# Rescheduling the FFN up-projection prologue: DRAM spill of the first-half results, prefetched operand sums, post-mixer gain folded into PSUM evacuation

A Trainium2 kernel in Tile, reviewed for correctness before it was run.

## The reference

~~~python
import jax, jax.numpy as jnp
from jax import lax
import numpy as np
D_MODEL = 2048
BATCH = 1
SEQ = 512
DEPTH = 1
CHUNK = 64
N_META = 16
HEAD_DIM = 128
D_ATTN = D_MODEL // 2
ATTN_HEADS = D_ATTN // HEAD_DIM
POOL_WINDOWS = (2, 4, 8, 16)
N_POOL_GROUPS = len(POOL_WINDOWS)
D_POOL = D_MODEL // 2
POOL_GROUP_DIM = D_POOL // N_POOL_GROUPS
D_FF = 11 * D_MODEL // 4
CONV_WIDTH = 3
Q_BLOCK = 128
EPS = 1e-6
SPLIT_SIZES = (D_ATTN, D_ATTN, D_ATTN, ATTN_HEADS, D_POOL, D_MODEL, D_MODEL)
SPLIT_IDX = tuple(int(i) for i in np.cumsum(SPLIT_SIZES)[:-1])
D_IN = sum(SPLIT_SIZES)
F_OFF = 3 * D_ATTN
kernel_name = 'hybrid_fox_pool_convffn'
def rmsnorm(x, g):
    xf = x.astype(jnp.float32)
    y = xf * lax.rsqrt(jnp.mean(xf * xf, axis=-1, keepdims=True) + EPS)
    return (y * g.astype(jnp.float32)).astype(x.dtype)
def forgetting_attention(q, k, v, logf):
    B, L, H, Dh = q.shape
    n_blocks = -(-L // Q_BLOCK)
    Lp = n_blocks * Q_BLOCK
    pad = ((0, 0), (0, Lp - L), (0, 0), (0, 0))
    q = jnp.pad(q, pad)
    k = jnp.pad(k, pad)
    v = jnp.pad(v, pad)
    logf = jnp.pad(logf, ((0, 0), (0, Lp - L), (0, 0)))
    c = jnp.cumsum(logf, axis=1)
    c = jnp.transpose(c, (0, 2, 1))
    scale = HEAD_DIM ** -0.5
    pos = jnp.arange(Lp)
    outs = []
    for i in range(n_blocks):
        q0, q1 = i * Q_BLOCK, (i + 1) * Q_BLOCK
        qb = q[:, q0:q1]
        kb = k[:, :q1]
        vb = v[:, :q1]
        s = jnp.einsum('bqhd,bkhd->bhqk', qb, kb).astype(jnp.float32) * scale
        bias = c[:, :, q0:q1, None] - c[:, :, None, :q1]
        mask = pos[q0:q1, None] >= pos[None, :q1]
        s = jnp.where(mask[None, None], s + bias, -jnp.inf)
        p = jax.nn.softmax(s, axis=-1).astype(vb.dtype)
        outs.append(jnp.einsum('bhqk,bkhd->bqhd', p, vb))
    o = jnp.concatenate(outs, axis=1)[:, :L]
    return o.reshape(B, L, H * Dh)
def multiscale_pool(u, pool_w, pool_scale):
    B, L, _ = u.shape
    uf = u.astype(jnp.float32).reshape(B, L, N_POOL_GROUPS, POOL_GROUP_DIM)
    csum = jnp.cumsum(uf, axis=1)
    pos = jnp.arange(L)
    outs = []
    for g, w in enumerate(POOL_WINDOWS):
        cg = csum[:, :, g]
        prev = jnp.pad(cg[:, :L - w], ((0, 0), (w, 0), (0, 0)))
        cnt = jnp.minimum(pos + 1, w).astype(jnp.float32)[None, :, None]
        outs.append((cg - prev) / cnt - uf[:, :, g])
    d = jnp.stack(outs, axis=2).astype(u.dtype)
    y = jnp.einsum('blgc,gcd->blgd', d, pool_w).reshape(B, L, D_POOL)
    return y * pool_scale
def mixer_block(h, w_in, b_in, w_attn_o, pool_w, pool_scale, w_pool_o, w_out):
    B, L, _ = h.shape
    z = h @ w_in + b_in
    q, k, v, f_logit, u, g_attn, g_pool = jnp.split(z, SPLIT_IDX, axis=-1)
    q = q.reshape(B, L, ATTN_HEADS, HEAD_DIM)
    k = k.reshape(B, L, ATTN_HEADS, HEAD_DIM)
    v = v.reshape(B, L, ATTN_HEADS, HEAD_DIM)
    logf = jax.nn.log_sigmoid(f_logit.astype(jnp.float32))
    attn = forgetting_attention(q, k, v, logf)
    pool = multiscale_pool(u, pool_w, pool_scale)
    m = jax.nn.sigmoid(g_attn) * (attn @ w_attn_o) + jax.nn.sigmoid(g_pool) * (pool @ w_pool_o)
    return m @ w_out
def causal_dwconv(a, conv_w, conv_b):
    L = a.shape[1]
    ap = jnp.pad(a, ((0, 0), (CONV_WIDTH - 1, 0), (0, 0)))
    out = conv_b
    for j in range(CONV_WIDTH):
        out = out + ap[:, j:j + L] * conv_w[j]
    return out
def conv_ffn(h, w_up, conv_w, conv_b, w_down):
    a = causal_dwconv(h @ w_up, conv_w, conv_b)
    gate, val = jnp.split(a, 2, axis=-1)
    return (jax.nn.gelu(gate, approximate=True) * val) @ w_down
def setup_inputs(seed: int = 0) -> dict:
    key = jax.random.key(seed)
    ks = jax.random.split(key, 18)
    f32 = jnp.float32
    nrm = lambda k, shape, s: jax.random.normal(k, shape, f32) * s
    gain = lambda k, n: jnp.ones((DEPTH, n), f32) + nrm(k, (DEPTH, n), 0.02)
    b_in = nrm(ks[4], (DEPTH, D_IN), 0.02)
    f_bias = jax.random.uniform(ks[5], (DEPTH, ATTN_HEADS), f32, 1.0, 5.0)
    b_in = b_in.at[:, F_OFF:F_OFF + ATTN_HEADS].add(f_bias)
    return {
        'x': nrm(ks[0], (BATCH, SEQ, D_MODEL), 1.0),
        'meta_tokens': nrm(ks[1], (N_META, D_MODEL), 1.0),
        'mix_pre_g': gain(ks[2], D_MODEL),
        'w_in': nrm(ks[3], (DEPTH, D_MODEL, D_IN), D_MODEL ** -0.5),
        'b_in': b_in,
        'w_attn_o': nrm(ks[6], (DEPTH, D_ATTN, D_MODEL), D_ATTN ** -0.5),
        'pool_w': nrm(ks[7], (DEPTH, N_POOL_GROUPS, POOL_GROUP_DIM, POOL_GROUP_DIM), POOL_GROUP_DIM ** -0.5),
        'pool_scale': jnp.ones((DEPTH, D_POOL), f32) + nrm(ks[8], (DEPTH, D_POOL), 0.1),
        'w_pool_o': nrm(ks[9], (DEPTH, D_POOL, D_MODEL), D_POOL ** -0.5),
        'w_out': nrm(ks[10], (DEPTH, D_MODEL, D_MODEL), D_MODEL ** -0.5),
        'mix_post_g': gain(ks[11], D_MODEL),
        'ffn_pre_g': gain(ks[12], D_MODEL),
        'w_ffn_up': nrm(ks[13], (DEPTH, D_MODEL, 2 * D_FF), D_MODEL ** -0.5),
        'ffn_conv_w': nrm(ks[14], (DEPTH, CONV_WIDTH, 2 * D_FF), CONV_WIDTH ** -0.5),
        'ffn_conv_b': nrm(ks[15], (DEPTH, 2 * D_FF), 0.02),
        'w_ffn_down': nrm(ks[16], (DEPTH, D_FF, D_MODEL), D_FF ** -0.5),
        'ffn_post_g': gain(ks[17], D_MODEL),
    }
def reference(x, meta_tokens, mix_pre_g, w_in, b_in, w_attn_o, pool_w, pool_scale, w_pool_o,
              w_out, mix_post_g, ffn_pre_g, w_ffn_up, ffn_conv_w, ffn_conv_b, w_ffn_down,
              ffn_post_g):
    B = x.shape[0]
    meta = jnp.broadcast_to(meta_tokens.astype(x.dtype)[None], (B, N_META, D_MODEL))
    r = jnp.concatenate([meta, x], axis=1)
    for l in range(DEPTH):
        h = rmsnorm(r, mix_pre_g[l])
        mix = mixer_block(h, w_in[l], b_in[l], w_attn_o[l], pool_w[l], pool_scale[l],
                          w_pool_o[l], w_out[l])
        r = r + rmsnorm(mix, mix_post_g[l])
        h = rmsnorm(r, ffn_pre_g[l])
        ff = conv_ffn(h, w_ffn_up[l], ffn_conv_w[l], ffn_conv_b[l], w_ffn_down[l])
        r = r + rmsnorm(ff, ffn_post_g[l])
    return r[:, N_META:]
_drawn_inputs = setup_inputs
def setup_inputs(seed=0):
    import zlib
    import numpy as np
    out = dict(_drawn_inputs(seed))
    spreads = {}
    factors = {'mix_pre_g': 2.981,
     'mix_post_g': 3.519,
     'ffn_pre_g': 3.493,
     'ffn_conv_b': 3.475,
     'ffn_post_g': 4.884}
    for name, (base, spread) in spreads.items():
        noise = np.random.default_rng([zlib.crc32(name.encode()), seed]).standard_normal(out[name].shape)
        drawn = base * np.exp(spread * noise) if base else spread * noise
        out[name] = __import__('jax').numpy.asarray(drawn.astype(out[name].dtype))
    for name, factor in factors.items():
        out[name] = (out[name] * factor).astype(out[name].dtype)
    return out
~~~

## The kernel before

This version passed the check below.

~~~python
from contextlib import ExitStack
import concourse.bass as bass
import concourse.tile as tile
from concourse import mybir
from concourse._compat import with_exitstack
F32 = mybir.dt.float32
F32R = mybir.dt.float32r
AF = mybir.ActivationFunctionType
OP = mybir.AluOpType
AX = mybir.AxisListType
PSUM = bass.MemoryType.PSUM
DRAM = bass.MemoryType.DRAM
RAW, HI, LO = 6, 4, 4
LOOK = 3
NOUT = 6
P = 128
D = 2048
KT = D // P
META = 16
SEQ = 512
L = META + SEQ
T0 = META - 2
NT = L - T0
NA = 258
NB = 256
HB = T0 + NA
H2 = L - NA
H = 8
DFF = 5632
FT = DFF // P
GRP = 4
NG = FT // GRP
EPS = 1e-6
NF = 62
NSP = 10
NEG = -1e30
SCALE = P ** -0.5
C_BIN = 0
C_G = [64, 80, 96, 112]
C_W = 128
C_B = C_W + 3 * 88
C_PS = C_B + 88
C_BF = C_PS + 8
C_N = C_BF + 1
def f32(ap):
    return ap.bitcast(F32)
@with_exitstack
def block(ctx, tc, xT, win, wf, wao, wpw, wpo, wout, wup, wdn, consts, out):
    nc = tc.nc
    ctx.enter_context(tc.manual_schedule())
    act, dve, pool, pe = nc.scalar, nc.vector, nc.gpsimd, nc.tensor
    cp = ctx.enter_context(tc.tile_pool(name="const", bufs=1))
    fp = ctx.enter_context(tc.tile_pool(name="act", bufs=NF))
    wp = ctx.enter_context(tc.tile_pool(name="wts", bufs=2))
    sp = ctx.enter_context(tc.tile_pool(name="small", bufs=4))
    psum = ctx.enter_context(ExitStack())
    pp = psum.enter_context(tc.tile_pool(name="psum", bufs=2, space=PSUM))
    dp = ctx.enter_context(tc.tile_pool(name="dram", bufs=1, space=DRAM))
    def F(name, dt=F32, n=L):
        return fp.tile([P, n], dt, name=name, tag="F")
    def mm_ps(name):
        return pp.tile([P, 1024], F32, name=name, tag="mm", bufs=3)
    def s_ps(name):
        return banks[0].tile([P, 512], F32, name=name, tag="s", bufs=banks[1])
    banks = [pp, 2]
    cs = cp.tile([P, C_N], F32, name="cs")
    def col(i, n=1):
        return cs[:, i:i + n]
    order = []
    for h in range(H):
        order += [("in", h), ("in", 8 + h), ("in", 16 + h)]
    LAG = 4
    for i in range(16 + LAG):
        if i < 16:
            order.append(("in", 32 + i))
        if i >= LAG and (i - LAG) % 2 == 0:
            order.append(("ao", (i - LAG) // 2))
    order += [("in", 24 + j) for j in range(8)]
    LAG2 = 2
    for i in range(16 + LAG2):
        if i < 16:
            order.append(("in", 48 + i))
        if i == 0:
            order.append(("pw",))
        if i >= LAG2 and (i - LAG2) % 2 == 0:
            order.append(("po", (i - LAG2) // 2))
    out_steps = [(i, (0,)) for i in (0, 1)] + [(i, (0, 1)) for i in range(2, NOUT)]
    out_steps += [(i, (0,)) for i in range(NOUT, KT)] + [(i, (1,)) for i in (0, 1, *range(NOUT, KT))]
    order += [("out", i) for i, _ in out_steps]
    NH = 6
    ups = lambda f0, f1: [("up", s * FT + f) for f in range(f0, f1) for s in (0, 1)]
    order += ups(0, NH) * 2
    order += [("pair", f) for f in range(NH, FT)]
    order += [("dn", g, m) for g in range(NG) for m in range(4)]
    srcs = {
        "in": lambda m: win[m], "ao": lambda c: wao[c], "pw": lambda: wpw, "po": lambda c: wpo[c],
        "out": lambda m: wout[m], "up": lambda m: wup[m], "dn": lambda g, m: wdn[g, m],
    }
    loads, units, base = [], [], []
    for key in order:
        base.append(len(units))
        if key[0] == "pair":
            at0 = len(loads)
            for m in (key[1], FT + key[1]):
                loads += [(wup[m], 0), (wup[m], 1024)]
            units += [(i, at0) for i in ("11", "12", "S2", "S1", "S3", "S4", "22")]
        else:
            for c in (0, 1024):
                units.append(("", len(loads)))
                loads.append((srcs[key[0]](*key[1:]), c))
    raws, ready, sums = {}, {}, {}
    at = {"load": 0, "conv": 0, "use": 0, "live": 0}
    NU = len(units)
    NL = len(loads)
    def load_next():
        n = at["load"]
        if n < NL:
            src, c = loads[n]
            raw = wp.tile([P, 1024], F32, name="wraw", tag="wraw", bufs=RAW)
            nc.sync.dma_start(raw, src[:, c:c + 1024])
            raws[n] = raw
            at["load"] += 1
            at["live"] += 1
    def raw_of(n):
        while at["load"] <= n:
            load_next()
        return raws.get(n)
    def drop(n):
        del raws[n]
        at["live"] -= 1
    def load_ahead():
        while at["load"] < NL and at["live"] < RAW:
            load_next()
    def unit_source(kind, n):
        if kind == "":
            return raw_of(n), lambda: drop(n)
        a11, a12, a21, a22 = (raw_of(n + i) for i in range(4))
        if kind == "11":
            return a11, lambda: None
        if kind == "12":
            return a12, lambda: None
        if kind == "22":
            return a22, lambda: drop(n + 3)
        if kind == "S3":
            def done():
                drop(n + 2)
                dve.tensor_tensor(a12, a12, sums["s2"], op=OP.subtract)
            return a21, done
        if kind == "S4":
            return a12, lambda: drop(n + 1)
        if kind == "S1":
            def done():
                dve.tensor_tensor(a21, a11, a21, op=OP.subtract)
                drop(n)
            return sums["s1"], done
        s1, s2 = (wp.tile([P, 1024], F32, name="wsum", tag="wsum", bufs=2) for _ in range(2))
        sums.update(s1=s1, s2=s2)
        dve.tensor_tensor(s1, a21, a22, op=OP.add)
        dve.tensor_tensor(s2, s1, a11, op=OP.subtract)
        return s2, lambda: None
    def convert_next(copy=act.copy):
        n = at["conv"]
        if n < NU - 8:
            kind, first = units[n]
            raw, done = unit_source(kind, first)
            hi = wp.tile([P, 1024], F32R, name="whi", tag="whi", bufs=HI)
            lo = wp.tile([P, 1024], F32R, name="wlo", tag="wlo", bufs=LO)
            copy(hi, raw)
            dve.tensor_tensor(lo, raw, f32(hi), op=OP.subtract)
            ready[n] = (hi, lo)
            done()
            at["conv"] += 1
    def prepare(n):
        while at["conv"] < min(NU - 8, n):
            convert_next()
    def weights(*key, ahead=1):
        n = at["use"]
        assert order[n] == key, (order[n], key)
        at["use"] += 1
        u = base[n]
        prepare(u + 2 + (2 if ahead else -1))
        if ahead:
            load_ahead()
        def w(t):
            if t >= 8 and ahead:
                prepare(u + 5)
                load_ahead()
            c = P * (t % 8)
            hi, lo = ready[u + t // 8]
            return hi[:, c:c + P], lo[:, c:c + P]
        return w
    def pair_weights(f):
        n = at["use"]
        assert order[n] == ("pair", f), (order[n], f)
        at["use"] += 1
        u = base[n]
        def unit(i):
            prepare(u + i + 1 + LOOK)
            load_ahead()
            hi, lo = ready[u + i]
            return lambda k: (hi[:, P * k:P * (k + 1)], lo[:, P * k:P * (k + 1)])
        return unit
    def last_weights(i):
        at["quarter"] = at.get("quarter", 2 * NL - 16)
        while at["quarter"] < min(2 * NL, 2 * NL - 16 + i + 5):
            q = at["quarter"]
            raw = raw_of(q // 2)[:, 512 * (q % 2):512 * (q % 2 + 1)]
            hi, lo = F("dh", F32R, 512), F("dl", F32R, 512)
            split(raw, hi, lo)
            last_w.append((hi, lo))
            at["quarter"] += 1
            if q % 2:
                drop(q // 2)
            load_ahead()
        return last_w[i]
    last_w = []
    class Side:
        def __init__(self):
            self.gens, self.wait = [], 0.0
        def add(self, gen):
            self.gens.append(gen)
        def tick(self, us):
            if self.gens:
                self.wait -= us
            while self.gens and self.wait <= 0:
                try:
                    self.wait += next(self.gens[0])
                except StopIteration:
                    self.gens.pop(0)
        def finish(self):
            while self.gens:
                self.wait = 0.0
                self.tick(0.0)
    side = Side()
    def split(src, hi, lo):
        act.copy(hi, src)
        dve.tensor_tensor(lo, src, f32(hi), op=OP.subtract)
    def mm3(parts, nk, w, x, more=False):
        us = sum(3 * (xs.stop - xs.start) / 2330.0 for _, xs in parts)
        for k in range(nk):
            wh, wl = w(k)
            xh, xl = x(k)
            for j, (a, b) in enumerate(((wh, xh), (wh, xl), (wl, xh))):
                for po, xs in parts:
                    pe.matmul(po, a, b[:, xs], start=k == 0 and j == 0 and not more,
                              stop=k == nk - 1 and j == 2, skip_group_check=more)
            side.tick(us)
    ones = cp.tile([P, P], F32, name="ones")
    pool.memset(ones, 1.0)
    ident = cp.tile([P, P], F32, name="ident")
    pool.affine_select(ident, ones, [[1, P]], OP.is_equal, 0.0, base=0, channel_multiplier=-1)
    def rstd_from(accs, dst, n, ps=None):
        if ps is None:
            ps, c0 = s_ps("ps_rs"), 0
            parts = [(slice(0, n), slice(0, n))]
        else:
            c0, parts = 248, FULL
        for po, c in parts:
            for j, t in enumerate(accs):
                pe.matmul(ps[:, po], ones, t[:, c], start=j == 0, stop=j == len(accs) - 1)
        a, s = F("rs_a", n=n), F("rs_s", n=n)
        dve.tensor_scalar(a, ps[:, c0:c0 + n], 1.0 / D, EPS, op0=OP.mult, op1=OP.add)
        act.activation(s, a, AF.Sqrt)
        dve.reciprocal(dst, s)
        dve.tensor_tensor(s, a, dst, op=OP.mult)
        dve.scalar_tensor_tensor(s, s, -0.5, dst, op0=OP.mult, op1=OP.mult)
        dve.scalar_tensor_tensor(dst, s, 1.5, dst, op0=OP.add, op1=OP.mult)
    FULL = [(slice(248, 512), slice(0, 264)), (slice(512, 776), slice(264, 528))]
    TAIL = [(slice(254, 512), slice(T0, HB)), (slice(512, 768), slice(HB, L))]
    wfr = cp.tile([P, KT * H + KT], F32, name="wfr")
    xr = [F("xr") for _ in range(KT)]
    nc.sync.dma_start(wfr, wf)
    for k in range(KT):
        nc.sync.dma_start(xr[k], xT[k])
        if k in (1, 7, 13, 15):
            load_next()
        if k == 2:
            nc.sync.dma_start(cs, consts)
    warm = sp.tile([P, 1], F32, name="warm", bufs=1)
    dve.memset(warm, 0.0)
    act.activation(warm, warm, AF.Identity)
    wf_s2 = [wp.tile([P, 8, P], F32R, name="wf_s", tag="wlo", bufs=LO) for _ in range(2)]
    wfr3 = wfr[:, :KT * H].rearrange("p (k m) -> p k m", m=H)
    dve.memset(f32(wf_s2[0]), 0.0)
    pool.memset(f32(wf_s2[1]), 0.0)
    def split_f(t):
        src = wfr3[:, 8 * t:8 * t + 8]
        act.copy(wf_s2[t][:, :, 0:H], src)
        dve.tensor_tensor(wf_s2[t][:, :, 32:32 + H], src, f32(wf_s2[t][:, :, 0:H]), op=OP.subtract)
    xh = [F("xh", F32R) for _ in range(KT)]
    xl = [F("xl", F32R) for _ in range(KT)]
    xacc = [F("acc"), F("acc")]
    sq = {}
    def square_sum(k):
        if k >= 2:
            (pool if k % 2 else dve).tensor_tensor(xacc[k % 2], xacc[k % 2], sq.pop(k), op=OP.add)
    pf, pq = [s_ps("pf"), s_ps("pf")], mm_ps("pq")
    w_f = lambda k: wf_s2[k // 8][:, k % 8]
    w_q = None
    for k in range(KT):
        g = wfr[:, KT * H + k:KT * H + k + 1]
        if k == 0:
            split_f(0)
        act.activation(xh[k], xr[k], AF.Identity, scale=g)
        dve.scalar_tensor_tensor(xl[k], xr[k], g, f32(xh[k]), op0=OP.mult, op1=OP.subtract)
        if k == 1:
            w_q = weights("in", 0, ahead=0)
            split_f(1)
        if k < 2:
            act.activation(xacc[k], xr[k], AF.Square)
        else:
            sq[k] = F("sq")
            if k % 2:
                pool.tensor_tensor(sq[k], xr[k], xr[k], op=OP.mult)
            else:
                act.activation(sq[k], xr[k], AF.Square)
        if k >= 3:
            square_sum(k - 3)
        for j, b in enumerate((xh, xl)):
            for po, xs in zip(pf, (slice(0, 264), slice(264, L))):
                pe.matmul(po[:, :264], w_f(k), b[k][:, xs], start=k == 0 and j == 0, stop=k == KT - 1 and j == 1)
        for kk in ((), (0, 1))[k == 1] if k < 2 else (k,):
            for j, (a, b) in enumerate(((0, xh), (0, xl), (1, xh))):
                for po, xs in TAIL:
                    pe.matmul(pq[:, po], w_q(kk)[a], b[kk][:, xs], start=kk == 0 and j == 0,
                              stop=kk == KT - 1 and j == 2)
        if k == 7:
            convert_next()
    for k in range(KT - 3, KT):
        square_sum(k)
    pq = pq[:, 254:768]
    rstd = cp.tile([P, L], F32, name="rstd")
    c_dram = dp.tile([H, L], F32, name="c_dram")
    ccol = cp.tile([P, 4, H], F32, name="ccol")
    ccol2 = cp.tile([2, H], F32, name="ccol2")
    cmeta = cp.tile([2, H, META], F32, name="cmeta")
    def norm_x():
        dve.tensor_tensor(xacc[0], xacc[0], xacc[1], op=OP.add)
        yield 8.0
        rstd_from(xacc[:1], rstd, L, mm_ps("ps_rs"))
    def forget():
        fx, fa, fb, fc = (F(n)[:H] for n in ("fx", "fa", "fb", "fc"))
        for e in range(2):
            c = slice(264 * e, 264 * e + 264)
            act.copy(fa[:, c], pf[e][32:32 + H, :264])
            dve.tensor_tensor(fx[:, c], fa[:, c], pf[e][:H, :264], op=OP.add)
        dve.tensor_tensor(fx, fx, rstd[:H], op=OP.mult)
        act.activation(fx, fx, AF.Identity, bias=cs[:H, C_BF:C_BF + 1])
        act.activation(fa, fx, AF.Abs)
        yield 2.0
        act.activation(fa, fa, AF.Exp, scale=-1.0)
        dve.tensor_scalar(fb, fa, 1.0, None, op0=OP.add)
        act.activation(fc, fb, AF.Ln)
        yield 2.0
        dve.tensor_scalar(fb, fb, -1.0, None, op0=OP.add)
        dve.tensor_tensor(fa, fa, fb, op=OP.subtract)
        dve.tensor_tensor(fc, fc, fa, op=OP.add)
        dve.scalar_tensor_tensor(fx, fx, 0.0, fc, op0=OP.min, op1=OP.subtract)
        yield 2.0
        cur, nxt = fx, fa
        sh = 1
        while sh < L:
            dve.tensor_copy(nxt[:, :sh], cur[:, :sh])
            dve.tensor_tensor(nxt[:, sh:], cur[:, sh:], cur[:, :L - sh], op=OP.add)
            cur, nxt = nxt, (fb if nxt is fa else fa)
            sh *= 2
            yield 2.0
        nc.gpsimd.dma_start(c_dram, cur)
        nc.gpsimd.dma_start(cmeta, c_dram[:, :META].unsqueeze(0).to_broadcast([2, H, META]))
        yield 12.0
        pc = s_ps("pc")
        for i in range(4):
            pe.transpose(pc[:, 8 * i:8 * i + 8], cur[:, META + P * i:META + P * (i + 1)], ident[:H, :H])
        dve.tensor_copy(ccol, pc[:, :32].rearrange("p (i h) -> p i h", h=H))
        pc2 = s_ps("pc2")
        pe.transpose(pc2[:2, :H], cur[:, T0:META], ident[:H, :H])
        dve.tensor_copy(ccol2, pc2[:2, :H])
    def proj(name, w, full):
        ps = mm_ps(name)
        parts = FULL if full else TAIL
        mm3([(ps[:, po], xs) for po, xs in parts], KT, w, lambda k: (xh[k], xl[k]))
        return ps[:, 248:776] if full else ps[:, 254:768]
    vmeta = cp.tile([P, H, META], F32, name="vmeta")
    ah, al = [None] * H, [None] * H
    s2 = cp.tile([2, H, META], F32, name="s2")
    def qkv(h):
        r = {}
        def evac(nm, base, full, ps):
            cols = slice(0, L) if full else slice(T0, L)
            b = col(C_BIN + base + h)
            t = F("t_" + nm)
            dve.tensor_tensor(t[:, cols], ps, rstd[:, cols], op=OP.mult)
            if nm == "v":
                act.activation(t, t, AF.Identity, bias=b)
                r["v"] = t
                dve.tensor_copy(vmeta[:, h, :], t[:, :META])
            else:
                hi, lo = F(nm + "h", F32R), F(nm + "l", F32R)
                act.activation(hi[:, cols], t[:, cols], AF.Identity, bias=b)
                dve.scalar_tensor_tensor(lo[:, cols], t[:, cols], b, f32(hi[:, cols]), op0=OP.add, op1=OP.subtract)
                r[nm] = (hi, lo)
        todo = []
        for nm, base, full in (("q", 0, False), ("k", 8, True), ("v", 16, True)):
            if h == 0 and nm == "q":
                todo.append((nm, base, full, pq))
                continue
            todo.append((nm, base, full, proj("p" + nm, weights("in", base + h), full)))
            if h == 0 and nm == "k":
                side.finish()
                side.add(forget())
            for e in todo:
                evac(*e)
            todo = []
        return r
    def crow_load(h):
        crow = F("crow")
        nc.gpsimd.dma_start(crow, c_dram[h:h + 1, :].to_broadcast([P, L]))
        return crow
    def normalise(s, st, nk):
        dve.reciprocal(st[:, 3:4], st[:, 2:3])
        dve.tensor_scalar(s[:, :nk], s[:, :nk], st[:, 3:4], None, op0=OP.mult)
    def attention(h, r):
        crow = crow_load(h)
        yield 3.0
        qh, ql = r["q"]
        kh, kl = r["k"]
        vT = r["v"]
        vh, vl = F("vh", F32R, SEQ), F("vl", F32R, SEQ)
        vmh = sp.tile([META, P], F32R, name="vmh", bufs=2)
        vml = sp.tile([META, P], F32R, name="vml", bufs=2)
        pv = s_ps("pv")
        for j in range(4):
            pe.transpose(pv[:, P * j:P * (j + 1)], vT[:, META + P * j:META + P * (j + 1)], ident)
        split(pv, vh, vl)
        pvm = s_ps("pvm")
        pe.transpose(pvm[:META, :P], vT[:, :META], ident)
        split(pvm[:META, :P], vmh, vml)
        yield 2.0
        p2 = s_ps("p2")
        for j, (a, b) in enumerate(((qh, kh), (qh, kl), (ql, kh))):
            pe.matmul(p2[:, :256], a[:, T0:T0 + P], b[:, :256], start=j == 0, stop=j == 2)
        dve.tensor_copy(s2[:, h, :], p2[:2, :META])
        yield 1.5
        probs = [None] * 4
        for i in (3, 2, 1, 0):
            q0 = META + P * i
            nk = q0 + P
            dd = F("dd")
            act.activation(dd[:, :nk], crow[:, :nk], AF.Identity, scale=-1.0, bias=ccol[:, i, h:h + 1])
            pool.affine_select(dd[:, q0:nk], dd[:, q0:nk], [[-1, P]], OP.is_ge, NEG, base=0, channel_multiplier=1)
            if i < 3:
                ps = s_ps("ps")
                parts = [(ps[:, :max(nk, 256)], slice(0, max(nk, 256)))]
                pss = ps[:, :nk]
            else:
                ps = mm_ps("ps3")
                parts = [(ps[:, po], xs) for po, xs in FULL]
                pss = ps[:, 248:776]
            for j, (a, b) in enumerate(((qh, kh), (qh, kl), (ql, kh))):
                for po, xs in parts:
                    pe.matmul(po, a[:, q0:nk], b[:, xs], start=j == 0, stop=j == 2)
            s = F("s")
            dve.scalar_tensor_tensor(s[:, :nk], pss, SCALE, dd[:, :nk], op0=OP.mult, op1=OP.add)
            st = sp.tile([P, 4], F32, name="st", bufs=6)
            dve.reduce_max(st[:, 0:1], s[:, :nk], axis=AX.X)
            dve.tensor_scalar(st[:, 1:2], st[:, 0:1], -1.0, None, op0=OP.mult)
            act.activation(s[:, :nk], s[:, :nk], AF.Exp, bias=st[:, 1:2], accum_out=st[:, 2:3])
            probs[i] = (s, st, nk)
            yield 2.6
            if i < 3:
                normalise(*probs[i + 1])
        normalise(*probs[0])
        yield 2.5
        pth, ptl = [None] * 4, [None] * 4
        for j in (3, 2, 1, 0):
            pt = (s_ps if j % 2 else mm_ps)("pt")
            for i in range(j, 4):
                pe.transpose(pt[:, P * i:P * (i + 1)], probs[i][0][:, META + P * j:META + P * (j + 1)], ident)
            hi, lo = F("pth", F32R, SEQ), F("ptl", F32R, SEQ)
            if j == 3:
                pool.memset(f32(hi[:, 256:384]), 0.0)
                pool.memset(f32(lo[:, 256:384]), 0.0)
            split(pt[:, P * j:512], hi[:, P * j:], lo[:, P * j:])
            pth[j], ptl[j] = hi, lo
            yield 1.4
        pm = s_ps("pm")
        for i in range(4):
            pe.transpose(pm[:META, P * i:P * (i + 1)], probs[i][0][:, :META], ident)
        mh, ml = F("pth", F32R, SEQ), F("ptl", F32R, SEQ)
        split(pm[:META], mh[:META], ml[:META])
        yield 3.0
        pa = s_ps("pa")
        steps = [(vmh, vml, mh[:META], ml[:META], 0)]
        for j in range(4):
            c = slice(P * j, P * (j + 1))
            steps.append((vh[:, c], vl[:, c], pth[j], ptl[j], min(P * j, 256)))
        for n, (a, b, c, d, q0) in enumerate(steps):
            for j, (u, w) in enumerate(((a, c), (a, d), (b, c))):
                pe.matmul(pa[:, q0:], u, w[:, q0:], start=n == 0 and j == 0, stop=n == 4 and j == 2)
        ah[h], al[h] = F("ah", F32R), F("al", F32R)
        split(pa, ah[h][:, META:], al[h][:, META:])
        yield 0
    def meta_queries():
        d2 = cp.tile([2, H, META], F32, name="d2")
        dve.tensor_tensor(d2, ccol2.unsqueeze(2).to_broadcast([2, H, META]), cmeta, op=OP.subtract)
        dve.scalar_tensor_tensor(s2, s2, SCALE, d2, op0=OP.mult, op1=OP.add)
        pool.affine_select(s2, s2, [[0, H], [-1, META]], OP.is_ge, NEG, base=T0, channel_multiplier=1)
        m2 = cp.tile([2, H], F32, name="m2")
        z2 = cp.tile([2, H], F32, name="z2")
        dve.reduce_max(m2, s2, axis=AX.X)
        dve.tensor_tensor(s2, s2, m2.unsqueeze(2).to_broadcast([2, H, META]), op=OP.subtract)
        act.activation(s2, s2, AF.Exp)
        dve.reduce_sum(z2, s2, axis=AX.X)
        dve.reciprocal(z2, z2)
        dve.tensor_tensor(s2, s2, z2.unsqueeze(2).to_broadcast([2, H, META]), op=OP.mult)
        mask = cp.tile([P, H, 2], F32, name="mask")
        m1 = cp.tile([P, H, 2], F32, name="m1")
        on = ones[:, :16].rearrange("p (h q) -> p h q", q=2)
        pool.affine_select(m1, on, [[-META, H], [0, 2]], OP.is_ge, 0.0, base=0, channel_multiplier=1)
        pool.affine_select(mask, m1, [[META, H], [0, 2]], OP.is_ge, 0.0, base=META - 1, channel_multiplier=-1)
        yield 4.0
        pt = s_ps("pt2")
        pe.transpose(pt[:, :2], s2.rearrange("q h k -> q (h k)"), ident[:2, :2])
        bd = cp.tile([P, H, 2], F32, name="bd")
        dve.tensor_tensor(bd, pt[:, :2].unsqueeze(1).to_broadcast([P, H, 2]), mask, op=OP.mult)
        vm = cp.tile([P, P], F32, name="vm")
        pvm = s_ps("pvm2")
        pe.transpose(pvm[:, :P], vmeta.rearrange("p h k -> p (h k)"), ident)
        dve.tensor_copy(vm, pvm[:, :P])
        yield 4.0
        pa = s_ps("pa2")
        pe.matmul(pa[:, :16], vm, bd.rearrange("p h q -> p (h q)"), start=True, stop=True)
        for h in range(H):
            split(pa[:, 2 * h:2 * h + 2], ah[h][:, T0:META], al[h][:, T0:META])
        yield 0
    def last_attention(h, r):
        yield from attention(h, r)
        yield from meta_queries()
    side.add(norm_x())
    for h in range(H):
        r = qkv(h)
        side.add(attention(h, r) if h < H - 1 else last_attention(h, r))
    def gate(name, m):
        return gate_act(proj(name, weights("in", m), False), m)
    def gate_act(ps, m):
        t = F("gt")
        dve.tensor_tensor(t[:, T0:], ps, rstd[:, T0:], op=OP.mult)
        act.activation(t[:, T0:], t[:, T0:], AF.Sigmoid, bias=col(C_BIN + m))
        return t
    def half_proj(name, w, i, xs_h, xs_l):
        ps = mm_ps(name)
        mm3([(ps[:, po], xs) for po, xs in TAIL], 8, lambda k: w(8 * (i % 2) + k), lambda k: (xs_h[k], xs_l[k]))
        return ps[:, 254:768]
    mp, sig = [], {}
    mp_dram = dp.tile([NSP, P, NT], F32, name="mp_dram")
    def mp_load(j):
        if j < NSP:
            mp[j] = F("mpl")
            nc.sync.dma_start(mp[j][:, T0:], mp_dram[j])
    def mp_store(j):
        if j < NSP:
            nc.sync.dma_start(mp_dram[j], mp[j][:, T0:])
    for i in range(16 + LAG):
        if i < 16:
            sig[i] = gate("pga", 32 + i)
        if i >= LAG:
            j = i - LAG
            if j == 0:
                side.finish()
            if j % 2 == 0:
                w = weights("ao", j // 2)
            ps = half_proj("pao", w, j, ah, al)
            m = sig.pop(j)
            dve.tensor_tensor(m[:, T0:], m[:, T0:], ps, op=OP.mult)
            mp.append(m)
            mp_store(j)
    yh, yl = [], []
    dh, dl = {}, {}
    def pool_out(g, w):
        for a in range(2):
            ps = mm_ps("py")
            mm3([(ps[:, po], xs) for po, xs in TAIL], 2, lambda k: w(4 * g + 2 * a + k),
                lambda k: (dh[2 * g + k], dl[2 * g + k]))
            s = col(C_PS + 2 * g + a)
            hi, lo = F("yh", F32R), F("yl", F32R)
            act.activation(hi[:, T0:], ps[:, 254:768], AF.Identity, scale=s)
            dve.scalar_tensor_tensor(lo[:, T0:], ps[:, 254:768], s, f32(hi[:, T0:]), op0=OP.mult, op1=OP.subtract)
            yh.append(hi)
            yl.append(lo)
    for j in range(8):
        ps = proj("pu", weights("in", 24 + j), True)
        u, d = F("u"), F("d")
        win_ = 2 << (j // 2)
        dve.tensor_tensor(u, ps, rstd, op=OP.mult)
        act.activation(u, u, AF.Identity, bias=col(C_BIN + 24 + j))
        a, sh, v = u, 1, 0
        while sh < win_:
            b = F("us")
            if win_ < 16:
                v += sh
                dve.tensor_tensor(b[:, v:], a[:, v:], a[:, v - sh:L - sh], op=OP.add)
            else:
                dve.tensor_copy(b[:, :sh], a[:, :sh])
                dve.tensor_tensor(b[:, sh:], a[:, sh:], a[:, :L - sh], op=OP.add)
            a, sh = b, sh * 2
        dve.scalar_tensor_tensor(d[:, T0:], a[:, T0:], 1.0 / win_, u[:, T0:], op0=OP.mult, op1=OP.subtract)
        if win_ == 16:
            dve.scalar_tensor_tensor(d[:, T0:T0 + 1], a[:, T0:T0 + 1], 1.0 / (T0 + 1), u[:, T0:T0 + 1],
                                     op0=OP.mult, op1=OP.subtract)
        dh[j], dl[j] = F("dh", F32R), F("dl", F32R)
        split(d[:, T0:], dh[j][:, T0:], dl[j][:, T0:])
    HALF = [(0, NA, T0), (H2 - T0, NA, H2)]
    mh, ml = [None] * KT, [None] * KT
    def split_m(e, ks):
        o, n, c = HALF[e]
        for k in ks:
            if e == 0:
                mh[k], ml[k] = F("mh", F32R), F("ml", F32R)
            s = slice(c + 2 * e, c + n)
            split(mp[k][:, s], mh[k][:, s], ml[k][:, s])
    for i in range(16 + LAG2):
        mp_load(i)
        if i < 16:
            ps = proj("pgp", weights("in", 48 + i), False)
            if i == 0:
                w = weights("pw")
                for g in range(4):
                    pool_out(g, w)
            sig[i] = gate_act(ps, 48 + i)
        if i >= LAG2:
            j = i - LAG2
            if j % 2 == 0:
                w = weights("po", j // 2)
            ps = half_proj("ppo", w, j, yh, yl)
            t = sig.pop(j)
            dve.tensor_tensor(t[:, T0:], t[:, T0:], ps, op=OP.mult)
            dve.tensor_tensor(mp[j][:, T0:], mp[j][:, T0:], t[:, T0:], op=OP.add)
            mp_store(j)
        if i == 16:
            for k in range(NSP):
                mp_load(k)
            split_m(0, range(NSP, 14))
            split_m(0, range(NSP))
        if i == 17:
            split_m(0, (14, 15))
    def split_m_later():
        for k in range(KT):
            yield 1.0
            split_m(1, [k])
    side.add(split_m_later())
    r_dram = dp.tile([KT, P, SEQ], F32, name="r_dram")
    h_dram = dp.tile([2, KT, P, NA], F32, name="h_dram")
    act_dram = dp.tile([FT, P, SEQ], F32, name="act_dram")
    hb = [[], []]
    mix = [[None] * KT for _ in range(2)]
    macc = [None, None]
    def mixer_out(i, es):
        w = weights("out", i)
        if len(es) == 2:
            big = mm_ps("pw2")
            pss = [big[:, :NA], big[:, 512:512 + NA]]
        else:
            pss = [s_ps("pw")[:, :NA]]
        mm3([(ps, slice(HALF[e][2], HALF[e][2] + NA)) for e, ps in zip(es, pss)], KT, w,
            lambda k: (mh[k], ml[k]))
        for e, ps in zip(es, pss):
            if mix[e][i] is None:
                both = F("mix", n=2 * NA)
                mix[e][i & ~1], mix[e][i | 1] = both[:, :NA], both[:, NA:]
            act.copy(mix[e][i], ps)
            sq = F("sq2", n=NA)
            act.activation(sq, ps, AF.Square)
            if macc[e] is None:
                macc[e] = sq
            else:
                dve.tensor_tensor(macc[e], macc[e], sq, op=OP.add)
    def mixer_norm(e, mix, acc, pace, pace2):
        o, n, c = HALF[e]
        yield 4.0
        rs1, rs2, acc2 = F("rs1", n=NA), F("rs2", n=NA), F("acc3", n=NA)
        xs = [None] * (KT + 3)
        def x_load(i):
            if i < KT:
                xs[i] = F("x2", n=NA)
                nc.sync.dma_start(xs[i], xT[i][:, c:c + n])
        for i in range(3):
            x_load(i)
        rstd_from([acc], rs1, n)
        sqs = [None] * KT
        skip = 2 * e or META - T0
        for i in range(KT + 2):
            yield pace
            if i < KT:
                t = mix[i]
                dve.scalar_tensor_tensor(t, t, col(C_G[1] + i), rs1, op0=OP.mult, op1=OP.mult)
            if i > 2:
                (dve if i % 2 else pool).tensor_tensor(acc2, acc2, sqs[i - 2], op=OP.add)
            if i < KT:
                pool.tensor_tensor(t, t, xs[i], op=OP.add)
                xs[i] = None
                x_load(i + 3)
                nc.sync.dma_start(r_dram[i][:, c + skip - META:c + n - META], t[:, skip:])
            if 1 <= i <= KT:
                sqs[i - 1] = F("sq3", n=NA) if i > 1 else acc2
                act.activation(sqs[i - 1], mix[i - 1], AF.Square)
        yield 2.0
        rstd_from([acc2], rs2, n)
        for i in range(KT + 1):
            yield pace2
            if i:
                hl = hb[e][i - 1]
                dve.tensor_tensor(hl[:, NA:], mix[i - 1], f32(hl[:, :NA]), op=OP.subtract)
            if i < KT:
                t = mix[i]
                dve.scalar_tensor_tensor(t, t, col(C_G[2] + i), rs2, op0=OP.mult, op1=OP.mult)
                hl = F("h2", F32R, 2 * NA)
                act.copy(hl[:, :NA], t)
                nc.sync.dma_start(h_dram[e, i], t)
                hb[e].append(hl)
    for n, (i, es) in enumerate(out_steps):
        mixer_out(i, es)
        if n == KT - 1:
            side.finish()
            side.add(mixer_norm(0, mix[0], macc[0], 2.2, 2.0))
    side.finish()
    side.add(mixer_norm(1, mix[1], macc[1], 1.8, 1.5))
    psum.close()
    banks[:] = psum.enter_context(tc.tile_pool(name="psum2", bufs=8, space=PSUM)), 8
    HK = KT // 2
    ts = {}
    def sums_of_h():
        for k in range(HK):
            t13, t24 = F("t13", n=2 * NA), F("t24", n=2 * NA)
            for t, parts in ((t13, ((0, k), (1, k))), (t24, ((1, HK + k), (0, HK + k)))):
                for j, (e, i) in enumerate(parts):
                    nc.sync.dma_start(t[:, NA * j:NA * (j + 1)], h_dram[e, i])
            yield 4.0
            b11, b12, b22, b21 = t13[:, :NA], t13[:, NA:], t24[:, :NA], t24[:, NA:]
            dve.tensor_tensor(b11, b12, b11, op=OP.subtract)
            dve.tensor_tensor(b12, b22, b12, op=OP.subtract)
            h13, l13 = F("h13", F32R, 2 * NA), F("l13", F32R, 2 * NA)
            act.copy(h13, t13)
            dve.tensor_tensor(b22, b22, b11, op=OP.subtract)
            dve.tensor_tensor(b21, b21, b22, op=OP.subtract)
            h24, l24 = F("h24", F32R, 2 * NA), F("l24", F32R, 2 * NA)
            act.copy(h24, t24)
            yield 1.5
            dve.tensor_tensor(l13, t13, f32(h13), op=OP.subtract)
            dve.tensor_tensor(l24, t24, f32(h24), op=OP.subtract)
            for name, h, l, j in (("T1", h13, l13, 0), ("T3", h13, l13, 1), ("T2", h24, l24, 0), ("T4", h24, l24, 1)):
                ts[name, k] = h[:, NA * j:NA * (j + 1)], l[:, NA * j:NA * (j + 1)]
            yield 1.5
    def h_block(e, k):
        hl = hb[e][k]
        return hl[:, :NA], hl[:, NA:]
    BLOCKS = {
        "11": lambda k: h_block(0, k), "21": lambda k: h_block(0, HK + k), "22": lambda k: h_block(1, HK + k),
        "T1": lambda k: ts["T1", k], "T2": lambda k: ts["T2", k],
        "T3": lambda k: ts["T3", k], "T4": lambda k: ts["T4", k],
    }
    yacc = [None] * KT
    def combine(zg, zv, f):
        v, g = F("cv", n=SEQ), F("cv", n=SEQ)
        ms = ((zg, g, f), (zv, v, FT + f))
        for z, a, m in ms:
            act.activation(a, z[:, 2:NT], AF.Identity, scale=col(C_W + 2 * 88 + m), bias=col(C_B + m))
        yield 2.2
        for z, a, m in ms:
            dve.scalar_tensor_tensor(a, z[:, 1:NT - 1], col(C_W + 88 + m), a, op0=OP.mult, op1=OP.add)
            dve.scalar_tensor_tensor(a, z[:, 0:SEQ], col(C_W + m), a, op0=OP.mult, op1=OP.add)
            yield 2.8
        act.activation(g, g, AF.Gelu_apprx_tanh)
        yield 2.8
        dve.tensor_tensor(g, g, v, op=OP.mult)
        nc.gpsimd.dma_start(act_dram[f], g)
        yield 0.1
    def up_half(e, m, z):
        w = weights("up", m)
        ps = s_ps("pu0")[:, :NA]
        mm3([(ps, slice(0, NA))], KT, w, lambda k: h_block(e, k))
        act.copy(z[:, NA * e:NT], ps[:, 2 * e:]) if e else act.copy(z[:, :NA], ps)
    def snap(src):
        t = sp.tile([P, NA], F32, name="snap", tag="snap", bufs=4)
        act.copy(t, src)
        return t
    def up_pair(f, late=None):
        unit = pair_weights(f)
        a, b, c = (s_ps(n)[:, :NA] for n in ("pua", "pub", "puc"))
        zg, zv = F("z"), F("z")
        def product(i, ps, block, more=False):
            mm3([(ps, slice(0, NA))], HK, unit(i), BLOCKS[block], more)
        product(0, a, "11")
        p1 = snap(a)
        product(1, b, "21")
        if late:
            side.add(late)
        product(2, a, "T2", True)
        dve.tensor_tensor(zg[:, :NA], p1, b, op=OP.add)
        u2 = snap(a)
        product(3, c, "T1")
        p5 = snap(c)
        product(4, a, "T3", True)
        product(5, c, "22", True)
        dve.tensor_tensor(zv[:, NA:NT], p5[:, 2:], a[:, 2:], op=OP.add)
        product(6, a, "T4", True)
        dve.tensor_tensor(zg[:, NA:NT], u2[:, 2:], c[:, 2:], op=OP.add)
        act.copy(zv[:, :NA], a)
        side.add(combine(zg, zv, f))
    zs = {}
    for e in range(2):
        if e == 1:
            side.finish()
            side.add(sums_of_h())
        for f in range(NH):
            for m in (f, FT + f):
                if e == 0:
                    zs[m] = F("z")
                up_half(e, m, zs[m])
            if e == 1:
                done = combine(zs.pop(f), zs.pop(FT + f), f)
                side.gens.insert(0, done) if side.gens else side.add(done)
    side.finish()
    acts = [[] for _ in range(NG)]
    def act_group(g):
        ys = []
        for f in range(GRP * g, GRP * (g + 1)):
            y = F("y", n=SEQ)
            nc.sync.dma_start(y, act_dram[f])
            ys.append(y)
        yield 3.0
        for y in ys:
            hi, lo = F("fh", F32R, SEQ), F("fl", F32R, SEQ)
            split(y, hi, lo)
            acts[g].append((hi, lo))
            yield 2.0
    for f in range(NH, FT):
        up_pair(f, act_group(0) if f == FT - 1 else None)
    def down(g, m4, xs, c0, n, sink):
        w = weights("dn", g, m4)
        for a in range(4):
            ps = s_ps("pd")
            mm3([(ps[:, :n], slice(c0, c0 + n))], GRP, lambda k: w(4 * a + k), lambda k: xs[k])
            sink(4 * m4 + a, ps[:, :n])
    def accumulate(i, ps):
        if yacc[i] is None:
            yacc[i] = F("yacc", n=SEQ)
            act.copy(yacc[i], ps)
        else:
            dve.tensor_tensor(yacc[i], yacc[i], ps, op=OP.add)
    for g in range(NG - 1):
        side.finish()
        side.add(act_group(g + 1))
        assert len(acts[g]) == GRP
        for m4 in range(4):
            down(g, m4, acts[g], 0, SEQ, accumulate)
        acts[g] = None
    side.finish()
    def final(c0, accs):
        rr = []
        def r_load(n):
            while len(rr) < min(n, KT // 2):
                i = 2 * len(rr)
                rr.append(F("rr", n=SEQ))
                nc.sync.dma_start(rr[-1].rearrange("p (a n) -> p a n", a=2),
                                  r_dram[i:i + 2, :, c0:c0 + 256].rearrange("a p n -> p a n"))
        r_load(KT // 2 if c0 else 4)
        yield 4.0
        rs3 = F("rs3", n=256)
        rstd_from(accs, rs3, 256)
        ys = [yacc[i][:, c0:c0 + 256] for i in range(KT)]
        def scale(eng, i):
            if c0:
                eng.tensor_tensor(ys[i], ys[i], rs3, op=OP.mult)
            else:
                dve.scalar_tensor_tensor(ys[i], ys[i], col(C_G[3] + i), rs3, op0=OP.mult, op1=OP.mult)
        def add_out(eng, i):
            eng.tensor_tensor(ys[i], ys[i], rr[i // 2][:, 256 * (i % 2):256 * (i % 2) + 256], op=OP.add)
            nc.sync.dma_start(out[i][:, c0:c0 + 256], ys[i])
        for i in range(0, KT - 1, 3):
            for f in (scale, add_out):
                for j, eng in enumerate((dve, dve, pool) if c0 else (dve, pool, pool)):
                    f(eng, i + j)
            r_load(i // 2 + 5)
            yield 2.2
        for f in (scale, add_out):
            f(dve, KT - 1)
    act.activation(warm, warm, AF.Sqrt)
    wl_ = [None] * KT
    for e in range(2):
        c0 = 256 * e
        acc = F("acc4", n=256)
        accs, todo = [acc], []
        def square(i, y):
            sq = F("sq4", n=256) if i else acc
            act.activation(sq, y, AF.Square)
            if e:
                act.activation(y, y, AF.Identity, scale=col(C_G[3] + i))
            if i >= KT - 3:
                accs.append(sq)
            elif i:
                (dve if i % 2 else pool).tensor_tensor(acc, acc, sq, op=OP.add)
        for i in range(KT):
            if e == 0:
                wl_[i] = last_weights(i)
            wh, wl = wl_[i]
            ps = s_ps("pd")
            mm3([(ps[:, :256], slice(c0, c0 + 256))], GRP,
                lambda k: (wh[:, P * k:P * (k + 1)], wl[:, P * k:P * (k + 1)]), lambda k: acts[NG - 1][k])
            y = yacc[i][:, c0:c0 + 256]
            dve.tensor_tensor(y, y, ps[:, :256], op=OP.add)
            todo.append((i, y))
            if i >= 2:
                square(*todo.pop(0))
        for t in todo:
            square(*t)
        side.add(final(c0, accs))
    side.finish()
_ORDER = ["xT", "win", "wf", "wao", "wpw", "wpo", "wout", "wup", "wdn", "consts"]
def _arrange(inputs):
    import numpy as np
    a = {k: np.asarray(v) for k, v in inputs.items()}
    r = np.concatenate([a["meta_tokens"], a["x"][0]], axis=0)
    w_in, b_in = a["w_in"][0], a["b_in"][0]
    cols = np.r_[0:3072, 3080:8200]
    def stationary(w):
        k, m = w.shape
        return w.reshape(k // P, P, m // P, P).transpose(2, 1, 0, 3)
    def pairs(w):
        s = stationary(w)
        return s.reshape(s.shape[0] // 2, 2, P, s.shape[2], P).transpose(0, 2, 1, 3, 4)
    def vec(v):
        return v.reshape(-1, P).T
    wd = a["w_ffn_down"][0].reshape(NG, GRP, P, 4, 4, P).transpose(0, 3, 2, 4, 1, 5)
    bf = np.zeros((P, 1), b_in.dtype)
    bf[:H, 0] = b_in[3072:3080]
    consts = np.concatenate(
        [vec(b_in[cols])] + [vec(a[n]) for n in ("mix_pre_g", "mix_post_g", "ffn_pre_g", "ffn_post_g")]
        + [vec(a["ffn_conv_w"][0][j]) for j in range(3)] + [vec(a["ffn_conv_b"][0]), vec(a["pool_scale"][0]), bf],
        axis=1)
    pw = np.stack([stationary(a["pool_w"][0][g]).transpose(1, 0, 2, 3) for g in range(4)])
    res = {
        "xT": r.T.reshape(KT, P, L),
        "win": stationary(w_in[:, cols]).reshape(64, P, 2048),
        "wf": np.concatenate([w_in[:, 3072:3080].reshape(KT, P, H).transpose(1, 0, 2).reshape(P, KT * H),
                              vec(a["mix_pre_g"][0])], axis=1),
        "wao": pairs(a["w_attn_o"][0]).reshape(8, P, 2048),
        "wpw": pw.transpose(1, 0, 2, 3, 4).reshape(P, 2048),
        "wpo": pairs(a["w_pool_o"][0]).reshape(8, P, 2048),
        "wout": stationary(a["w_out"][0]).reshape(KT, P, 2048),
        "wup": stationary(a["w_ffn_up"][0]).reshape(2 * FT, P, 2048),
        "wdn": wd.reshape(NG, 4, P, 2048),
        "consts": consts,
    }
    return {k: np.ascontiguousarray(v) for k, v in res.items()}
def kernel(**inputs):
    import numpy as np
    import concourse.bacc as bacc
    from concourse.bass_utils import run_bass_kernel_spmd
    arrays = _arrange(inputs)
    nc = bacc.Bacc("TRN2", target_bir_lowering=False, num_devices=1)
    args = [nc.dram_tensor(n, arrays[n].shape, F32, kind="ExternalInput").ap() for n in _ORDER]
    out = nc.dram_tensor("out", (KT, P, SEQ), F32, kind="ExternalOutput").ap()
    with tile.TileContext(nc) as tc:
        block(tc, *args, out)
    r = run_bass_kernel_spmd(nc, [arrays], core_ids=[0])
    got = r.results[0]["out"]
    return np.ascontiguousarray(got.transpose(2, 0, 1).reshape(1, SEQ, D))
~~~

## The change

The change aims to keep the tensor engine fed around the switch from plain up-projections to the seven-product pairs. The first-half results of the six plain pairs go to `z_dram` instead of staying in SBUF, and `sums_of_h` loads one step ahead. The combines now queue behind the sums and run on into the pair loop, so the `side.finish()` before that loop is dropped. The post-mixer gain moves into the ScalarE evacuation, and the first mixer norm runs at a tighter pace.

~~~diff
--- before.py
+++ after.py
@@ -650,8 +650,9 @@
     side.add(split_m_later())
     r_dram = dp.tile([KT, P, SEQ], F32, name="r_dram")
     h_dram = dp.tile([2, KT, P, NA], F32, name="h_dram")
     act_dram = dp.tile([FT, P, SEQ], F32, name="act_dram")
+    z_dram = dp.tile([2 * NH, P, NA], F32, name="z_dram")
     hb = [[], []]
     mix = [[None] * KT for _ in range(2)]
     macc = [None, None]
     def mixer_out(i, es):
@@ -666,9 +667,9 @@
         for e, ps in zip(es, pss):
             if mix[e][i] is None:
                 both = F("mix", n=2 * NA)
                 mix[e][i & ~1], mix[e][i | 1] = both[:, :NA], both[:, NA:]
-            act.copy(mix[e][i], ps)
+            act.activation(mix[e][i], ps, AF.Identity, scale=col(C_G[1] + i))
             sq = F("sq2", n=NA)
             act.activation(sq, ps, AF.Square)
             if macc[e] is None:
                 macc[e] = sq
@@ -691,9 +692,9 @@
         for i in range(KT + 2):
             yield pace
             if i < KT:
                 t = mix[i]
-                dve.scalar_tensor_tensor(t, t, col(C_G[1] + i), rs1, op0=OP.mult, op1=OP.mult)
+                dve.tensor_tensor(t, t, rs1, op=OP.mult)
             if i > 2:
                 (dve if i % 2 else pool).tensor_tensor(acc2, acc2, sqs[i - 2], op=OP.add)
             if i < KT:
                 pool.tensor_tensor(t, t, xs[i], op=OP.add)
@@ -720,33 +721,38 @@
     for n, (i, es) in enumerate(out_steps):
         mixer_out(i, es)
         if n == KT - 1:
             side.finish()
-            side.add(mixer_norm(0, mix[0], macc[0], 2.2, 2.0))
+            side.add(mixer_norm(0, mix[0], macc[0], 1.8, 1.6))
     side.finish()
     side.add(mixer_norm(1, mix[1], macc[1], 1.8, 1.5))
     psum.close()
     banks[:] = psum.enter_context(tc.tile_pool(name="psum2", bufs=8, space=PSUM)), 8
     HK = KT // 2
     ts = {}
     def sums_of_h():
-        for k in range(HK):
+        def load(k):
             t13, t24 = F("t13", n=2 * NA), F("t24", n=2 * NA)
             for t, parts in ((t13, ((0, k), (1, k))), (t24, ((1, HK + k), (0, HK + k)))):
                 for j, (e, i) in enumerate(parts):
                     nc.sync.dma_start(t[:, NA * j:NA * (j + 1)], h_dram[e, i])
-            yield 4.0
+            return t13, t24
+        nxt = load(0)
+        yield 4.0
+        for k in range(HK):
+            (t13, t24), nxt = nxt, load(k + 1) if k + 1 < HK else None
             b11, b12, b22, b21 = t13[:, :NA], t13[:, NA:], t24[:, :NA], t24[:, NA:]
             dve.tensor_tensor(b11, b12, b11, op=OP.subtract)
             dve.tensor_tensor(b12, b22, b12, op=OP.subtract)
             h13, l13 = F("h13", F32R, 2 * NA), F("l13", F32R, 2 * NA)
             act.copy(h13, t13)
             dve.tensor_tensor(b22, b22, b11, op=OP.subtract)
             dve.tensor_tensor(b21, b21, b22, op=OP.subtract)
+            yield 2.0
             h24, l24 = F("h24", F32R, 2 * NA), F("l24", F32R, 2 * NA)
             act.copy(h24, t24)
+            dve.tensor_tensor(l13, t13, f32(h13), op=OP.subtract)
             yield 1.5
-            dve.tensor_tensor(l13, t13, f32(h13), op=OP.subtract)
             dve.tensor_tensor(l24, t24, f32(h24), op=OP.subtract)
             for name, h, l, j in (("T1", h13, l13, 0), ("T3", h13, l13, 1), ("T2", h24, l24, 0), ("T4", h24, l24, 1)):
                 ts[name, k] = h[:, NA * j:NA * (j + 1)], l[:, NA * j:NA * (j + 1)]
             yield 1.5
@@ -773,13 +779,21 @@
         yield 2.8
         dve.tensor_tensor(g, g, v, op=OP.mult)
         nc.gpsimd.dma_start(act_dram[f], g)
         yield 0.1
-    def up_half(e, m, z):
+    def up_half(e, n, m):
         w = weights("up", m)
         ps = s_ps("pu0")[:, :NA]
+        z = F("z") if e else F("z0", n=NA)
+        if e:
+            nc.sync.dma_start(z[:, :NA], z_dram[n])
         mm3([(ps, slice(0, NA))], KT, w, lambda k: h_block(e, k))
-        act.copy(z[:, NA * e:NT], ps[:, 2 * e:]) if e else act.copy(z[:, :NA], ps)
+        if e:
+            act.copy(z[:, NA:NT], ps[:, 2:])
+        else:
+            act.copy(z, ps)
+            nc.gpsimd.dma_start(z_dram[n], z)
+        return z
     def snap(src):
         t = sp.tile([P, NA], F32, name="snap", tag="snap", bufs=4)
         act.copy(t, src)
         return t
@@ -805,22 +819,16 @@
         product(6, a, "T4", True)
         dve.tensor_tensor(zg[:, NA:NT], u2[:, 2:], c[:, 2:], op=OP.add)
         act.copy(zv[:, :NA], a)
         side.add(combine(zg, zv, f))
-    zs = {}
     for e in range(2):
         if e == 1:
             side.finish()
             side.add(sums_of_h())
         for f in range(NH):
-            for m in (f, FT + f):
-                if e == 0:
-                    zs[m] = F("z")
-                up_half(e, m, zs[m])
+            zg, zv = (up_half(e, 2 * f + j, j * FT + f) for j in (0, 1))
             if e == 1:
-                done = combine(zs.pop(f), zs.pop(FT + f), f)
-                side.gens.insert(0, done) if side.gens else side.add(done)
-    side.finish()
+                side.add(combine(zg, zv, f))
     acts = [[] for _ in range(NG)]
     def act_group(g):
         ys = []
         for f in range(GRP * g, GRP * (g + 1)):
~~~

## The check

The check is the build for the chip, then a run in the instruction-level simulator with its race detector on. The run must end, and the outputs must be finite and agree with the reference within bounds. The ways it can end:

A. it passes
B. a data race: two accesses to the same memory (SBUF, PSUM or DRAM) that nothing orders, a PSUM bank conflict among them
C. a semaphore race: a wait that different increments can meet, or an increment or clear that is not ordered with a wait and can change what the wait sees
D. deadlock or hang: instructions wait on each other for ever, whether the build finds the cycle, the simulator stops, or the run times out
E. NaN or inf turns up in an output or on the way
F. wrong values: finite, but they differ from the reference by more than the check allows
G. a read of memory that was never written or still holds another tile's data, or an access out of bounds
H. the build refuses the kernel: no space, an operand or instruction that the hardware rules do not allow, or a check of the builder such as low-precision accumulation
I. the chip stops the program with an error

## The review, before the run

**Gain fold.** `act.activation(mix[e][i], ps, AF.Identity, scale=col(C_G[1] + i))` scales only the stored copy. The square still reads `ps`, so the RMS statistic is unchanged. The later multiply by `rs1` gives the same product up to rounding. Safe.

**z_dram.** Twelve slices are written with index `2 * f + j` at `e == 0` and read with the same index at `e == 1`. Shapes are [P, NA] on both sides. It is a Tile DRAM tile like `h_dram`, so the read waits for the write. Columns 0:258 come from DRAM and 258:514 from `ps[:, 2:]`, so every column that `combine` reads is written. Safe.

**Trace order.** Each `up_half` ticks 16 × 3·258/2330 = 5.315 µs, so the twelve at `e == 1` give 63.8 µs. `sums_of_h` yields 4 + 8·5 = 44 µs. Every `ts[...]` key therefore exists before `up_pair` needs it. No KeyError.

**Faster first mixer norm.** Late in the out steps the F tag holds 32 `mh`/`ml`, about 8 second-half `mix`, 13 `h2`, 2 first-half `mix` and a few temporaries. That is about 58 of 62. Safe.

**PSUM.** The `s` tag has 8 one-bank buffers and the pair code is unchanged. Safe.

**Slots of tag "F" (NF = 62) during `e == 1`.** This area deserves the least trust.

- `hb[0]` and `hb[1]` hold 16 tiles each, 32 in all. The last plain half still reads all of `hb[1]`. `hb[0]` and `hb[1][8:]`, 24 tiles, stay until the last pair.
- Each k of `sums_of_h` leaves four lasting tiles (`h13`, `l13`, `h24`, `l24`), 32 in all, also needed until the last pair.
- Each `up_half` takes a full `F("z")` before its matmuls. Only `combine` releases it.
- `side.add(combine(zg, zv, f))` now appends behind `sums_of_h`. No combine starts before side time 44, which is in the ninth half.

Step k of the sums starts at 4 + 5k. At k = 5 (time 29, sixth half) the live tiles are:

- 32 `hb`;
- 20 finished sums;
- 6 `z`;
- 4 `t13`/`t24`, because the prefetch already holds the next pair.

That is 62. The next first write, `act.copy(h13, t13)`, needs a 63rd slot.

The tiles that could free one are all released later in program order. `z` needs a combine. `hb[1][0:8]` needs the twelfth half, whose weights need later ScalarE conversions. `t13` needs `l13`, which reads this `h13`. In manual program order ScalarE stops here and the tensor engine then runs out of converted weights.

Letting other work pass does not save it. Suppose the tensor engine finished all twelve halves and freed `hb[1][0:8]`. Tiles of the tag are still first written in code order. By step k = 7 the demand is 24 `hb` + 32 sums + 8 `z` = 64, plus any `t` still live. The combines that would free `z` need their own `cv` tiles, which come later in the tag's order. The cycle closes: sums wait for `z`, `z` waits for combine, combine waits behind the sums.

The previous version avoided this. It inserted each combine at the front, which retired `z` tiles early and held the sums back. `side.finish()` then completed the sums after `hb[1][0:8]` was dead. Its peak was 56 lasting tiles plus a few, inside 62. The spill removes 12 tiles from `e == 0`, but the same 12 come back at `e == 1` with a longer life.

The missing `side.finish()` also leaves a combine backlog: about eight `z` beside 56 lasting tiles at the first pair, again over 62.

SBUF capacity itself is unchanged. The failure is a slot wait that cannot be met, which the build should report as a deadlock.

Chances: A 6%, B 1%, C 1%, D 86%, E 0.5%, F 1.5%, G 1%, H 2.5%, I 0.5%.

Forecast: D

## The result

The version deadlocked.

~~~text
DeadlockException: Deadlock detected!
Tile h13_14843 (needed by I-14845, InstTensorCopy from kernel.py::747) is waiting for a slot of tag 'F' of pool 'act' (bufs=62); all of that tag's slots are held by h13_14454, h13_14533, h13_14612, h13_14691, h13_14770, h24_14487, h24_14566, h24_14645, h24_14714, h24_14793, h2_13010, h2_13036, h2_13064, h2_13084, h2_13110, h2_13130, h2_13162, h2_13185, h2_13205, h2_13236, h2_13256, h2_13282, h2_13314, h2_13331, h2_13357, h2_13377, h2_14028, h2_14045, h2_14075, h2_14092, h2_14118, h2_14135, h2_14165, h2_14182, h2_14208, h2_14235, h2_14255, h2_14278, h2_14298, h2_14325, h2_14345, h2_14368, l13_1 [cut]
Tile wraw_14852 (needed by I-14853, InstDMACopy from kernel.py::120) is waiting for a slot of tag 'wraw' (without tag= or offset=, a tile's tag is its name) of pool 'wts' (bufs=6); all of that tag's slots are held by wraw_14593, wraw_14637, wraw_14675, wraw_14723, wraw_14757, wraw_14805.
If the tiles on a line above must be live at the same time, raise bufs= for their tag or give some of them another tag.
  line 971, in kernel: with tile.TileContext(nc) as tc:
~~~

## The repair

A later version passed the same check. Against the failing version:

~~~diff
--- before.py
+++ after.py
@@ -88,6 +88,7 @@
     out_steps += [(i, (0,)) for i in range(NOUT, KT)] + [(i, (1,)) for i in (0, 1, *range(NOUT, KT))]
     order += [("out", i) for i, _ in out_steps]
     NH = 6
+    KE = 5
     ups = lambda f0, f1: [("up", s * FT + f) for f in range(f0, f1) for s in (0, 1)]
     order += ups(0, NH) * 2
     order += [("pair", f) for f in range(NH, FT)]
@@ -729,32 +730,27 @@
     banks[:] = psum.enter_context(tc.tile_pool(name="psum2", bufs=8, space=PSUM)), 8
     HK = KT // 2
     ts = {}
-    def sums_of_h():
-        def load(k):
+    def sums_of_h(ks):
+        for k in ks:
             t13, t24 = F("t13", n=2 * NA), F("t24", n=2 * NA)
             for t, parts in ((t13, ((0, k), (1, k))), (t24, ((1, HK + k), (0, HK + k)))):
                 for j, (e, i) in enumerate(parts):
                     nc.sync.dma_start(t[:, NA * j:NA * (j + 1)], h_dram[e, i])
-            return t13, t24
-        nxt = load(0)
-        yield 4.0
-        for k in range(HK):
-            (t13, t24), nxt = nxt, load(k + 1) if k + 1 < HK else None
+            yield 3.0
             b11, b12, b22, b21 = t13[:, :NA], t13[:, NA:], t24[:, :NA], t24[:, NA:]
             dve.tensor_tensor(b11, b12, b11, op=OP.subtract)
             dve.tensor_tensor(b12, b22, b12, op=OP.subtract)
-            h13, l13 = F("h13", F32R, 2 * NA), F("l13", F32R, 2 * NA)
+            h13, h24 = F("h13", F32R, 2 * NA), F("h24", F32R, 2 * NA)
             act.copy(h13, t13)
             dve.tensor_tensor(b22, b22, b11, op=OP.subtract)
             dve.tensor_tensor(b21, b21, b22, op=OP.subtract)
+            act.copy(h24, t24)
             yield 2.0
-            h24, l24 = F("h24", F32R, 2 * NA), F("l24", F32R, 2 * NA)
-            act.copy(h24, t24)
-            dve.tensor_tensor(l13, t13, f32(h13), op=OP.subtract)
-            yield 1.5
-            dve.tensor_tensor(l24, t24, f32(h24), op=OP.subtract)
-            for name, h, l, j in (("T1", h13, l13, 0), ("T3", h13, l13, 1), ("T2", h24, l24, 0), ("T4", h24, l24, 1)):
-                ts[name, k] = h[:, NA * j:NA * (j + 1)], l[:, NA * j:NA * (j + 1)]
+            for names, h, t in ((("T1", "T3"), h13, t13), (("T2", "T4"), h24, t24)):
+                lo = F("lt", F32R, 2 * NA)
+                dve.tensor_tensor(lo, t, f32(h), op=OP.subtract)
+                for j, name in enumerate(names):
+                    ts[name, k] = h[:, NA * j:NA * (j + 1)], lo[:, NA * j:NA * (j + 1)]
             yield 1.5
     def h_block(e, k):
         hl = hb[e][k]
@@ -823,11 +819,14 @@
     for e in range(2):
         if e == 1:
             side.finish()
-            side.add(sums_of_h())
+            side.add(sums_of_h(range(KE)))
         for f in range(NH):
             zg, zv = (up_half(e, 2 * f + j, j * FT + f) for j in (0, 1))
             if e == 1:
-                side.add(combine(zg, zv, f))
+                side.gens.insert(0, combine(zg, zv, f))
+    side.finish()
+    side.add(sums_of_h(range(KE, HK)))
+    side.finish()
     acts = [[] for _ in range(NG)]
     def act_group(g):
         ys = []
~~~

## Which parts matter

Each of these was run through the same check:

- only the part of the repair at lines 91 to 91 (from `ups = lambda f0, f1: [("up", s * FT + f) for f in range(f0, f1) for s `) of the failing version: deadlocked, as before

## Why

**The fault.** During the second pass (`e == 1`), too many tiles of tag `"F"` are live at once. The cause is `side.add(combine(zg, zv, f))` behind `side.add(sums_of_h())`, with `load(k + 1)` prefetched inside the sums. The pool has `NF = 62` slots.

**Which trip.** The tool's waiter is the first write of `h13_14843`, an InstTensorCopy at line 747, which is `act.copy(h13, t13)`. The holder list shows five `h13`, five `h24` and 32 `h2`. The sums stay live for the pairs, so five held `h13` mean k = 0 to 4 are done and the waiter is k = 5.

**The count.**
- 32 `h2` tiles.
- 5 × 4 = 20 finished sums.
- 4 `t13`/`t24`: two of k = 5 and two prefetched for k = 6.
- 6 `z`. A half lasts 5.3 µs of side time and step 5 starts at 29, inside the sixth half.

That makes 62. The printed list is cut after the first `l13`, so 42 of these are printed in full and the other 20 rest on the code.

**Code order.** All 62 holders are first written before I-14845. Everything that would release one is traced after it:
- `z` needs `combine`, which is queued behind all the sums.
- `hb[1][0:8]` is read until the twelfth half, whose weights need later `copy(hi, raw)` on ScalarE.
- `t13` and `t24` of k = 5 are last read by the `l13` and `l24` subtractions, and the first of these reads this very `h13`.
- The prefetched pair needs step 6, and the sums and other `h2` need the pairs.

I-14845 holds up ScalarE, and every release lies behind it or behind ScalarE work that follows it.

**The second line of the message.** `wraw_14852` comes later in code order. Its slot is freed by a weight conversion. The number gap fits the two DVE subtractions of step 5 and one conversion, both after I-14845, so this wait is most likely a consequence of the first.

**The repair.** `NF` stays at 62 and lifetimes change, so it cures the shortage rather than hiding it.

- `side.gens.insert(0, combine(zg, zv, f))` retires `z` tiles soon after each pair of halves. It also holds the sums back, since a combine takes 10.7 µs of side time and two halves take 10.6.
- `sums_of_h(range(KE))` caps the sums at 20 tiles while all 32 `h2` are needed.
- The first `side.finish()` drains combines and early sums. The last three steps are then traced after `hb[1][0:8]` is dead. Step 7 peaks at 24 + 28 + 2 + 4 = 58, plus any leftover combine tiles.
- Dropping the prefetch saves two tiles. By count this is not enough alone: 60 are held at k = 5, `h13` and `h24` fill the pool, and `l13`, first written after them, finds no slot (not run).

The one part that was run, `KE = 5` alone, deadlocked as before. It defines a name that nothing uses there. The rename to `lt` has no bearing. The repair leaves the gain fold, the `mixer_norm` pace and `z_dram` as they were.

**Not settled.** The `sums_of_h` rewrite and the queue change were not run apart. The earlier passing version had front insertion and one `side.finish()` with all eight steps in a single generator, so restoring those two is probably the smallest cure (not run). Whether the split at `KE` is needed is open. The failing version would also carry about eight `z` beside 56 lasting tiles into the first pair, a second overflow by count (not run).

## On a chip

The fault stops the build, so as shown no program reaches a chip. If these waits were issued anyway they could never be met, and the Trainium skill's page "Debugging Trainium Hangs" lists an unsatisfiable set of waits as a cause of hangs. No chip run is shown.

## The review in hindsight

The review was right in letter and in place. The deciding step was the count at k = 5: 32 `hb`, 20 sums, 6 `z` and 4 `t13`/`t24` make 62, and then `act.copy(h13, t13)` "needs a 63rd slot". The tool names that instruction, and the five `h13`, five `h24` and 32 `h2` it prints agree. Just as useful was listing, for each kind of holder, what releases it and finding every release later in code order.

One supporting step is a grant, not a traced state. "Suppose the tensor engine finished all twelve halves" is followed by a count with only 8 `z` at k = 7. The matmuls of the last four halves are allowed to pass there, but their `z` are first written after step 7's tiles and so hold no slot yet. The sum of 64 is over 62 even with that grant. ScalarE's program order already closed the cycle without it.

The earlier version's peak, "56 lasting tiles plus a few", was stated rather than counted in full. The passing result is what supports it.

## What to carry to other kernels

When a change reorders background work or adds a prefetch, recount the live tiles of every shared tag at each step, including tiles held only because their consumer now sits further back in a queue. For each holder, find the instruction that releases it and check that these do not all come after the waiting first write on an in-order engine. Saving slots in one phase does not help the next phase if the same tiles return there with a longer life. A few slots saved, such as by removing one prefetch, should be checked against the whole step that follows.
